# A change to a kernel

A Trainium2 kernel in raw Bass. Each change is traced through the code before it is run; then its result is given, and at the end why.

## The inputs

From the reference program:

~~~python
D_MODEL = 1024
BATCH = 1
SEQ = 256
DEPTH = 2
DEC_BATCH = 8
DEC_SEQ = 8
PAST_LEN = 2048
PAGE_SIZE = 128
D_MIX = D_MODEL
D_A = D_MIX // 2
N_A = 64
H_A = D_A // N_A
D_B = D_MIX - D_A
H_B = 4
DK_B = D_B // H_B
R_W = 64
R_A = 64
R_G = 128
RWKV_COLS = 3 * D_A + R_W + R_A + R_G
MLSTM_COLS = 4 * D_B + 2 * H_B
IN_COLS = RWKV_COLS + MLSTM_COLS
RWKV_SPLITS = [D_A, 2 * D_A, 3 * D_A, 3 * D_A + R_W, 3 * D_A + R_W + R_A]
MLSTM_SPLITS = [2 * D_B, 3 * D_B, 4 * D_B, 4 * D_B + H_B]
CONV_W = 4
CHUNK = 64
D_FF = 2816
ALPHA = (2.0 * DEPTH) ** 0.25
BETA = (8.0 * DEPTH) ** -0.25
LN_EPS = 1e-5
GN_EPS = 64e-5
MH_EPS = 1e-6
kernel_name = 'hymba_rwkv7_mlstm_macaron_deepnorm_step'
~~~

The reference program's inputs, by name, type and shape:

~~~text
x_prompt: float32 [1, 256, 1024]
x_sample: float32 [8, 8, 1024]
state_shift: float32 [2, 8, 1792]
state_wkv: float32 [2, 8, 8, 64, 64]
state_conv: float32 [2, 8, 3, 1024]
state_C: float32 [2, 8, 4, 128, 128]
state_n: float32 [2, 8, 4, 128]
state_m: float32 [2, 8, 4]
ffn1_wg: float32 [2, 1024, 2816]
ffn1_wu: float32 [2, 1024, 2816]
ffn1_wd: float32 [2, 2816, 1024]
ln1_g: float32 [2, 1024]
ln1_b: float32 [2, 1024]
w_in: float32 [2, 1024, 3848]
mu_shift: float32 [2, 1792]
w0: float32 [2, 512]
w2: float32 [2, 64, 512]
a0: float32 [2, 512]
a2: float32 [2, 64, 512]
g2: float32 [2, 128, 512]
k_k: float32 [2, 512]
k_a: float32 [2, 512]
r_k: float32 [2, 8, 64]
gn_g: float32 [2, 512]
gn_b: float32 [2, 512]
conv_w: float32 [2, 4, 1024]
conv_b: float32 [2, 1024]
i_bias: float32 [2, 4]
f_bias: float32 [2, 4]
mh_g: float32 [2, 512]
w_out: float32 [2, 1024, 1024]
ln2_g: float32 [2, 1024]
ln2_b: float32 [2, 1024]
ffn2_wg: float32 [2, 1024, 2816]
ffn2_wu: float32 [2, 1024, 2816]
ffn2_wd: float32 [2, 2816, 1024]
ln3_g: float32 [2, 1024]
ln3_b: float32 [2, 1024]
~~~

## The kernel

This version passes the check below. Parts that the changes do not touch are left out, as marked.

~~~python
import math
from contextlib import ExitStack
import concourse.bass as bass
from concourse import mybir
ALU = mybir.AluOpType
ACT = mybir.ActivationFunctionType
F32 = mybir.dt.float32
F32R = mybir.dt.float32r
AX_X = mybir.AxisListType.X
P = 128
NEG = -1e30
E_HALF = math.exp(-0.5)
class Signal:
    def __init__(self, sem, n, head=0):
        self.sem, self.n, self.head = sem, n, head
    def by(self, L, k):
        return L * self.n + (self.head + k)
def hymba_kernel(nc, I, O):
    DEPTH, DM, FF = I["ffn1_wg"].shape
    TP = I["x_prompt"].shape[1]
    SB, ST, _ = I["x_sample"].shape
    TS = SB * ST
    T = TP + TS
    HA, NA = I["state_wkv"].shape[2:4]
    HB, DK = I["state_C"].shape[2:4]
    CW = I["conv_w"].shape[1]
    DA, DB = HA * NA, HB * DK
    RW = I["w2"].shape[1]
    ALPHA = (2.0 * DEPTH) ** 0.25
    LN_EPS, GN_EPS, MH_EPS = 1e-5, 64e-5, 1e-6
    KSCALE = DK ** -0.5
    KT = DM // P
    NFF = FF // P
# ... lines 34 to 37 left out
    NRW = 3 * NJ + 2
    NQK = 2 * DB // P
    NIN = NQK + 2 * HB + NRW
    TV, TO, TR = NQK, NQK + HB, NQK + 2 * HB
    RCOLS = I["mu_shift"].shape[1]
    GCOL = RCOLS + 4 * DB
    LEAD = CW - 1
    SEG = LEAD + ST
    S0C = LEAD + TP
    W = S0C + SB * SEG
    NTT = 3
    TT = [(0, P), (P, P), (2 * P, TS)]
    assert T == 320 and TP == 2 * P and NA == CH == TS and 2 * NA == P == DK and RW == CH and KT == 8 and ST == 8
# ... lines 51 to 67 stand in the diff
        def sb(name, shape, dt=F32):
            return ctx.enter_context(nc.sbuf_tensor(name, shape, dt))
        def signal(name, n, head=0):
            return Signal(ctx.enter_context(nc.semaphore(name)), n, head)
        raw = sb("raw", [P, RS, KT * P])
        whi = sb("whi", [P, RS, KT * P], F32R)
        wlo = sb("wlo", [P, RS, KT * P], F32R)
        x = sb("x", [P, KT, T])
        with ExitStack() as split:
            xh = split.enter_context(nc.sbuf_tensor("xh", [P, KT, T], F32R))
            xl = split.enter_context(nc.sbuf_tensor("xl", [P, KT, T], F32R))
# ... lines 79 to 102 left out
        with ExitStack() as hidden:
            hh = hidden.enter_context(nc.sbuf_tensor("hh", [P, NFF, T], F32R))
            hl = hidden.enter_context(nc.sbuf_tensor("hl", [P, NFF, T], F32R))
# ... lines 106 to 108 left out
        def area(at, *dims, rows=P, of=scratch):
            n = math.prod(dims)
            assert at + n <= of.shape[1], (at, dims)
# ... lines 112 to 116 left out
        FB = 16000 + RCOLS + 2 * DB
        silu = area(FB, 2, T)
        hval = area(FB + 2 * T, 2, T)
# ... lines 120 to 126 left out
        proj = area(0, NIN, W)
        zflat = z[:, :, :].rearrange("p a b -> p (a b)")
        A0 = NIN * W
# ... lines 130 to 190 left out
        snew = z[:, :, :].rearrange("p a b -> p (a b)")[:, 0:SB * NJ * NA].rearrange(
            "p (b j n) -> p b j n", b=SB, j=NJ)
        s0sum = area(15872, NJ, 2, 2, TS, rows=NA)
        wkv_out = area(0, SB, NJ, 2, NA, rows=NA)
        pwkv_out = area(15872, NJ, 2, NA, rows=NA)
        yr = area(21632, NCH, NJ, NA)
        yc = area(10752, NCH, NJ, NA)
# ... lines 198 to 204 stand in the diff
        ident_ready = signal("ident_ready", 0, 1)
        consts = signal("consts", 0, 1)
        rows_in = signal("rows_in", 0, 16 * NTT)
        x_turned = signal("x_turned", 0, KT)
        x0_ready = signal("x0_ready", 0, KT)
        x0_hi = signal("x0_hi", 0, KT)
        x_ready = signal("x_ready", 3 * KT, KT)
# ... lines 212 to 230 left out
        proj_ready = signal("proj_ready", NIN, RS)
# ... lines 232 to 312 left out
        NSTEP = sum(NLV)
# ... lines 314 to 355 left out
        def seqs(ap):
            s = ap.shape
            names = " ".join(f"q{i}" for i in range(len(s) - 1))
            return ap.rearrange(f"{names} (b t) -> {names} b t", t=ST)
        def hist(ap):
            s = ap.shape
# ... lines 362 to 364 left out
        def bcast(ap, dim, n):
            sh = list(ap.shape)
# ... lines 367 to 395 left out
        def turn(pe, out, src):
            rows = src.shape[0]
            if tuple(src.shape) == (P, P):
                return pe.transpose(out, src, ident[:, :])
            return pe.matmul(out, src, ident[0:rows, 0:rows], start=True, stop=True)
# ... lines 401 to 435 left out
        def tensor_mixers(pe, L):
            pe.wait_ge(proj_ready.sem, proj_ready.by(L, NIN))
            pe.wait_ge(n0_ready.sem, n0_ready.by(L, 1))
            pe.wait_ge(cols_ready.sem, cols_ready.by(L, 1))
            for n in range(NRW):
                src = proj[:, TR + n, S0C - SEG:W].rearrange("p (s t) -> p s t", t=SEG)[:, :, SEG - 1]
                last = pe.transpose(bank[4 + n // 4][0:SB + 1, (n % 4) * P:(n % 4 + 1) * P], src, ident[:, :])
# ... lines 443 to 589 left out
            for c in range(NCH):
# ... lines 591 to 606 left out
                turns = S0_TURNS.get(c, ((), (), ()))
                for b in turns[0]:
# ... lines 609 to 614 left out
                for b in turns[1]:
# ... lines 616 to 634 left out
                for b in turns[2]:
# ... lines 636 to 703 left out
        def copy_ends(act, L):
            act.activation(ends[:, :, :, :], proj[:, 0:NQK, S0C - SEG:W].rearrange(
                "p n (s t) -> p n s t", t=SEG)[:, :, :, SEG - LEAD:SEG], ACT.Copy)
            act.activation(seqs(vs[:, :, :]), hist(proj[:, TV:TO, :])[:, :, :, LEAD:SEG],
                           ACT.Copy).then_inc(ends_ready.sem, 1)
# ... lines 709 to 717 left out
        def copy_ends_out(act, L):
            act.wait_ge(ends_turned.sem, ends_turned.by(L, 1))
            for i in range(2):
                last = act.activation(ctail[:, i * 512:(i + 1) * 512], bank[4 + i][0:LEAD * (SB + 1), :], ACT.Copy)
            last.then_inc(ends_out.sem, 1)
        def copy_keys_values(act, L, n):
            rows = TT[n][1]
            act.wait_ge(kv_turned.sem, kv_turned.by(L, n + 1))
            act.activation(kt[0:rows, n, :, :], bank[4][0:rows, :].rearrange("p (h d) -> p h d", h=HB), ACT.Copy)
            act.activation(va[0:rows, n, :, 0:DK], bank[5][0:rows, :].rearrange("p (h d) -> p h d", h=HB),
                           ACT.Copy).then_inc(kv_ready.sem, 1)
        def copy_gate_columns(act, L):
            act.wait_ge(n0_turned.sem, n0_turned.by(L, 1))
            act.activation(n0[:, :, :], bank[6][:, 0:SB * HB].rearrange("p (b h) -> p b h", b=SB),
                           ACT.Copy).then_inc(n0_ready.sem, 1)
            act.wait_ge(cols_turned.sem, cols_turned.by(L, 1))
            for n in range(NTT):
                rows = TT[n][1]
                src = bank[7][0:rows, n * 4 * HB:(n + 1) * 4 * HB].rearrange("p (q h) -> p q h", q=4)
                act.activation(cols[0:rows, n, 0, :], src[:, 0, :], ACT.Copy)
                last = act.activation(cols[0:rows, n, 1:4, :], src[:, 1:4, :], ACT.Exp)
            last.then_inc(cols_ready.sem, 1)
        def scalar_mixers(act, L):
            act.wait_ge(tail_turned.sem, tail_turned.by(L, 1))
            for i in range(4):
                n = min(512, RCOLS - i * 512)
                last = act.activation(tail[:, i * 512:i * 512 + n], bank[4 + i][0:SB + 1, 0:n], ACT.Copy)
            last.then_inc(tail_ready.sem, 1)
            for n in range(NTT):
# ... lines 747 to 757 left out
                for g in range(2):
                    last = act.activation(num[0:rows, n, 2 * g:2 * g + 2, :], bank[3 + g][0:rows, 0:2 * (DK + 1)]
                                          .rearrange("p (h d) -> p h d", h=2), ACT.Copy)
# ... lines 761 to 772 left out
            act.activation(nrow[:, :], bank[5][0:HB + SB * HB, 0:P], ACT.Copy).then_inc(nrow_ready.sem, 1)
# ... lines 774 to 794 left out
            for j in range(NJ):
                last = act.activation(gg[:, j, :], bank[j][:, 0:T], ACT.Copy)
# ... lines 797 to 807 left out
            for q in range(2):
                part = slice(q * CH, (q + 1) * CH)
                last = act.activation(zv[part, :, :, 1 - q, :], rm[part, 2 * NJ:3 * NJ, :].rearrange(
                    "p j (c t) -> p j c t", t=CH), ACT.Copy)
            last.then_inc(zv_ready.sem, 1)
            act.activation(yb[:, :, :], yb_new[:, :, :], ACT.Copy).then_inc(yb_moved.sem, 1)
            act.wait_ge(ab_ready.sem, ab_ready.by(L, 1))
            act.wait_ge(k_ready.sem, k_ready.by(L, 1))
            for i, (of_v, c) in enumerate(TURNS):
                act.wait_ge(turned.sem, turned.by(L, i + 1))
                act.activation((uv if of_v else bkt)[:, c, :, :, :].rearrange("p j s t -> p (j s t)"),
                               bank[4 + i % 4][:, :], ACT.Copy).then_inc(turned_out.sem, 1)
            for n, (lv, c) in enumerate(LEVELS):
                act.wait_ge(x_mm.sem, x_mm.by(L, n + 1))
                if lv < NLV[c] - 1:
                    last = act.activation(xi[:, c, :, :], bank[2 + n % 2][:, :].rearrange(
                        "p (j s) -> p j s", j=NJ), ACT.Copy)
                if lv:
                    last = act.activation(xti[:, c, :, :], bank[4 + n % 2][:, :].rearrange(
                        "p (j s) -> p j s", j=NJ), ACT.Copy)
                last.then_inc(x_copied.sem, 1)
            for c in range(NCH):
                if c == NPC:
                    act.wait_ge(s0_mm.sem, s0_mm.by(L, 1))
                    for g in range(2):
                        last = act.activation(s0sum[:, 2 * g:2 * g + 2, :, :, :].rearrange("p j q s t -> p (j q s t)"),
                                              bank[6 + g][0:NA, :], ACT.Copy)
                    last.then_inc(s0sum_ready.sem, 1)
                act.wait_ge(r_mm.sem, r_mm.by(L, c + 1))
                act.activation(rsb[:, :, :], bank[0][:, 0:NJ * NA].rearrange("p (j v) -> p j v", j=NJ),
                               ACT.Copy).then_inc(r_ready.sem, 1)
                turns = S0_TURNS.get(c, ((), (), ()))
                for b in turns[0] + turns[1]:
                    act.wait_ge(s0_turned.sem, s0_turned.by(L, b + 1))
                    act.activation(s0[:, b, :, :], bank[4 + b % 2][:, 0:NJ * NA].rearrange("p (j v) -> p j v", j=NJ),
                                   ACT.Copy).then_inc(s0_ready.sem, 1)
                act.wait_ge(y_mm.sem, y_mm.by(L, c + 1))
                act.activation(yr[:, c, :, :], bank[2][:, 0:NJ * NA].rearrange("p (j v) -> p j v", j=NJ),
                               ACT.Copy).then_inc(y_ready.sem, 1)
                for b in turns[2]:
                    act.wait_ge(s0_turned.sem, s0_turned.by(L, b + 1))
                    act.activation(s0[:, b, :, :], bank[4 + b % 2][:, 0:NJ * NA].rearrange("p (j v) -> p j v", j=NJ),
                                   ACT.Copy).then_inc(s0_ready.sem, 1)
# ... lines 851 to 853 left out
            act.activation(xh[:, NJ:KT, :], yb[:, :, :], ACT.Copy).then_inc(mix_hi.sem, 1)
            act.wait_ge(pw_turned.sem, pw_turned.by(L, 1))
            act.activation(pwkv_out[:, :, :, :].rearrange("p j q k -> p (j q k)"), bank[ST_BANKS[0]][0:NA, :],
                           ACT.Copy).then_inc(sw_ready.sem, 1)
            for b in range(SB):
                if b == 3:
                    act.wait_ge(ya_ready.sem, ya_ready.by(L, 1))
                    act.activation(xh[:, 0:NJ, :], ya[:, :, :], ACT.Copy).then_inc(mix_hi.sem, 1)
                act.wait_ge(sw_turned.sem, sw_turned.by(L, b + 1))
                act.activation(wkv_out[:, b, :, :, :].rearrange("p j q k -> p (j q k)"),
                               bank[ST_BANKS[b + 1]][0:NA, :], ACT.Copy).then_inc(sw_ready.sem, 1)
# ... lines 865 to 873 left out
        def gate_sums(dve, L):
# ... lines 875 to 879 left out
            stt(out=row[:, 3, :], in0=row[:, 1, :], scalar=0.0, in1=row[:, 2, :], op0=ALU.min, op1=ALU.subtract)
# ... lines 881 to 883 left out
            tt(row[:, 5, :], row[:, 0, :], row[:, 4, :], ALU.subtract)
# ... lines 885 to 902 left out
            tt(seqs(row[:, 9, TP:T]), per_seq(lim[:, 8:8 + SB]), seqs(m_[:, TP:T]), ALU.subtract)
            stt(out=row[:, 10, :], in0=b_, scalar=-1.0, in1=m_, op0=ALU.mult, op1=ALU.subtract)
            for at in (0, P):
                ts(row[:, 11, at:at + P], g_[:, at:at + P], m_[:, at + P - 1:at + P], None, ALU.subtract)
            tt(seqs(row[:, 11, TP:T]), seqs(g_[:, TP:T]), per_seq(m_[:, TP + ST - 1:T:ST]),
               ALU.subtract).then_inc(rows_ready.sem, 1)
# ... lines 909 to 921 left out
        def vector_mixers(dve, L):
# ... lines 923 to 987 left out
            tt(heads(hc), heads(hc), wide(1), ALU.subtract)
# ... lines 989 to 1020 left out
            cur = proj[:, TR:NIN, :]
# ... lines 1022 to 1058 left out
            tt(e2[:, :, :], cum[:, :, :], lw[:, :, :], ALU.subtract).then_inc(cumx_ready.sem, 1)
# ... lines 1060 to 1137 left out
            tt(hd(yc), hd(yr), st(0), ALU.subtract)
# ... lines 1139 to 1155 left out
            tt(xl[:, NJ:KT, :], yb[:, :, :], xh[:, NJ:KT, :].bitcast(F32), ALU.subtract)
# ... lines 1157 to 1166 left out
            tt(xl[:, 0:NJ, :], ya[:, :, :], xh[:, 0:NJ, :].bitcast(F32), ALU.subtract).then_inc(mix_ready.sem, 1)
        def make_constants(pool):
# ... lines 1169 to 1175 left out
            sel_(out=ident[:, :], in_=ident[:, :], compare_op=ALU.not_equal, fill=1.0, base=0, pattern=[[-1, P]],
# ... lines 1177 to 1182 left out
            for q in range(2):
                part = slice(q * CH, (q + 1) * CH)
                ms(headones[part, part], 1.0)
                for kind in range(2):
                    for incl in range(2):
                        m = scmask[part, kind, incl, :]
                        sel_(out=m, in_=m, compare_op=ALU.is_ge, fill=0.0, base=incl - 1, pattern=[[1, CH]],
# ... lines 1190 to 1195 left out
                sel_(out=bm, in_=bm, compare_op=ALU.is_ge, fill=0.0, base=0, pattern=[[-ST, SB]],
                     channel_multiplier=1)
            for q in range(2):
                part = slice(q * CH, (q + 1) * CH)
                bm = bmask[part, :]
                sel_(out=bm, in_=bm, compare_op=ALU.is_ge, fill=0.0, base=ST - 1, pattern=[[ST, SB]],
                     channel_multiplier=-1)
                for incl in range(2):
                    m = seqs(scmask[part, 1, incl, :])
                    sel_(out=m, in_=m, compare_op=ALU.is_ge, fill=0.0, base=0, pattern=[[-ST, SB], [0, ST]],
                         channel_multiplier=1)
                for lv in range(6):
# ... lines 1208 to 1210 left out
                    sel_(out=m, in_=m, compare_op=ALU.is_ge, fill=0.0, base=-b if lv else 0,
                         pattern=[[-2 * b, n], [0, b]], channel_multiplier=1)
            m = negmask[:, 0, :]
            sel_(out=m, in_=m, compare_op=ALU.is_ge, fill=NEG, base=0, pattern=[[1, P]], channel_multiplier=-1)
            m = negmask[0:TS, 1, 0:TS]
            sel_(out=m, in_=m, compare_op=ALU.is_ge, fill=NEG, base=0, pattern=[[1, TS]], channel_multiplier=-1)
            for h in range(HB):
                m = sel[:, h, :]
                sel_(out=m, in_=m, compare_op=ALU.is_equal, fill=0.0, base=-h, pattern=[[0, P]],
# ... lines 1220 to 1225 left out
            for q in range(2):
                part = slice(q * CH, (q + 1) * CH)
                for lv in range(6):
                    b = 1 << lv
                    m = lvmask[part, lv, :].rearrange("p (g s t) -> p g s t", s=2, t=b)[:, :, int(lv == 0), :]
                    sel_(out=m, in_=m, compare_op=ALU.is_ge, fill=0.0, base=2 * b - 1 if lv else 0,
                         pattern=[[2 * b, CH // (2 * b)], [0, b]], channel_multiplier=-1)
            m = seqs(negmask[0:TS, 1, 0:TS])
            sel_(out=m, in_=m, compare_op=ALU.is_ge, fill=NEG, base=0, pattern=[[-ST, SB], [0, ST]],
                 channel_multiplier=1)
            for q in range(2):
                part = slice(q * CH, (q + 1) * CH)
                for lv in range(6):
                    m = lvmask[part, lv, :]
                    sel_(out=m, in_=m, compare_op=ALU.not_equal, fill=1.0, base=0, pattern=[[-1, CH]],
                         channel_multiplier=1)
            pool.nop().then_inc(consts.sem, 1)
        def start_layer(pool, L):
            at = 0
            lay = lambda w: w[bass.ds(L, 1)]
            for name, n in (("mu_shift", NRW), ("w0", NJ), ("a0", NJ), ("k_k", NJ), ("k_a", NJ), ("r_k", NJ),
                            ("gn_g", NJ), ("gn_b", NJ), ("mh_g", NJ), ("conv_b", NQK), ("conv_w", CW * NQK)):
                w = lay(I[name])
                if name == "r_k":
                    src = w.rearrange("l (j h) n -> (l j) (h n)", h=2)
                elif name == "conv_w":
                    src = w.rearrange("l c (n p) -> (l c n) p", p=P)
                else:
                    src = w.rearrange("l (n p) -> (l n) p", p=P)
                pool.dma_start(vrow1[at:at + n, :], src).then_inc(vrows_in.sem, 16)
# ... lines 1256 to 1264 left out
        def pool_mixers(pool, L):
# ... lines 1266 to 1274 left out
            for q, at in enumerate((0, 32)):
                src = lay(I["w_in"])[:, :, GCOL + q * HB:GCOL + (q + 1) * HB].rearrange(
                    "l (k p) n -> p (l k) n", p=P)
                dma(gatew[:, :, at:at + HB], src).then_inc(gatew_in.sem, 16)
# ... lines 1279 to 1376 left out
            for b in range(SB):
                last = pool.tensor_tensor(s0[:, b, :, :], s0[:, b, :, :],
                                          bcast(dlast[:, :, NPC + b:NPC + b + 1], 2, NA), ALU.mult)
            last.then_inc(s0_decayed.sem, 1)
            pool.wait_ge(sw_ready.sem, sw_ready.by(L, SB + 1))
            carry(pool)
            dma(lay(O["p_wkv"]).rearrange("l b h v k -> v (l b h) k"),
# ... lines 1384 to 1391 stand in the diff
                        body(first + u, i)
            else:
                for u in range(RS * turns):
                    body(first + u, 0)
            for u in range(RS * turns, count):
                body(first + u, 0)
        LN_SUMS = [(bank[4], bank[5]), (bank[0], bank[1]), (bank[4], bank[5])]
        WO_BANKS = (5, 6, 7, 4)
        GROUP = (4, KT - 1, 4)
        @block.sync
        def _(sp):
            tok = [I["x_prompt"][0, 0:P, :], I["x_prompt"][0, P:2 * P, :],
# ... lines 1404 to 1414 stand in the diff
                    def up(p, i):
# ... lines 1416 to 1422 stand in the diff
                            src = wd[bass.ds(L, 1), bass.ds((i * RS + (p - first)) * 2 * P, 2 * P),
                                     half * 4 * P:(half + 1) * 4 * P]
                            load(p, i, src.rearrange("l (k p) n -> p (l k) n", p=P))
                        each(sp, first, NDN, down)
                ffn(U1, I["ffn1_wg"], I["ffn1_wu"], I["ffn1_wd"])
                each(sp, WI, TR, lambda p, i: load(p, i, columns(I["w_in"], (i * RS + (p - WI)) * P + RCOLS)))
                each(sp, WI + TR, NRW, lambda p, i: load(p, i, columns(I["w_in"], (i * RS + (p - WI - TR)) * P)))
                each(sp, WO, KT, lambda p, i: load(p, i, columns(I["w_out"], (i * RS + (p - WO)) * P)))
                ffn(U2, I["ffn2_wg"], I["ffn2_wu"], I["ffn2_wd"])
            for n, (at, rows) in enumerate(TT):
                sp.wait_ge(end_low.sem, n + 1)
                sp.wait_ge(end_high.sem, n + 1)
                dst = (O["y_prompt"][0, at:at + rows, :] if n < 2 else O["y_sample"].rearrange("b t d -> (b t) d"))
                sp.dma_start(dst, xrows[0:rows, n, :]).then_inc(y_out.sem, 16)
            sp.wait_ge(y_out.sem, 16 * NTT)
        def three_passes(pe, out, slot, at, hi, lo, start, stop):
            w_hi, w_lo = whi[:, slot, at:at + P], wlo[:, slot, at:at + P]
            pe.matmul(out, w_hi, hi, start=start, stop=False)
            pe.matmul(out, w_hi, lo, start=False, stop=False)
            return pe.matmul(out, w_lo, hi, start=False, stop=stop)
        @block.tensor
        def _(pe):
            pe.wait_ge(ident_ready.sem, 1)
            pe.wait_ge(rows_in.sem, 16 * NTT)
            for k in range(KT):
                for n, (at, rows) in enumerate(TT):
# ... lines 1449 to 1467 stand in the diff
                def ln_sums_of_group(which):
                    pe.wait_ge(group_ready.sem, group_ready.by(L, which + 1))
                    for out, src in zip(LN_SUMS[which], (zsum, sqsum)):
                        pe.matmul(out[:, 0:T], ones[:, :], src, start=True, stop=False)
                def ln_sums(which):
                    sums = LN_SUMS[which]
                    for o in range(GROUP[which], KT):
# ... lines 1475 to 1479 left out
                def ffn(base, f, which):
                    def up(p, i):
                        d = p - base
                        if d % 2 == 0:
                            pe.wait_ge(up_done.sem, up_done.by(L, f * NFF + (RS // 2) * i + d // 2 - 1))
                        chunk_of_columns(p, i, bank[d % RS][:, 0:T])
                    pe.wait_ge(up_done.sem, up_done.by(L, f * NFF))
                    first_chunks(base, 2 * f, [bank[n][:, 0:T] for n in range(LOOK)])
                    up(base + LOOK, 0)
                    each(pe, base + RS, NUP - RS, up)
                    if f == 0:
                        pe.wait_ge(vrows_in.sem, vrows_in.by(L, 16 * 17))
                        pe.transpose(bank[7][:, 0:NV1], vrow1[0:NV1, :], ident[0:NV1, 0:NV1])
                        pe.transpose(bank[7][:, NV1:NV1 + NV2], vrow2[0:NV2, :],
                                     ident[0:NV2, 0:NV2]).then_inc(vec_turned.sem, 1)
                        pe.wait_ge(vec_ready.sem, vec_ready.by(L, 1))
                    for half in range(2):
                        first = base + NUP + half * NDN
                        banks = [bank[4 * (1 - half) + o][:, 0:T] for o in range(4)]
                        if half:
                            pe.wait_ge(up_done.sem, up_done.by(L, (f + 1) * NFF))
                        def down(p, i, c=None):
                            pe.wait_ge(lo_ready.sem, lo_ready.by(L, RS * i + p + 1))
                            if half == 0:
                                pe.wait_ge(hl_done.sem, hl_done.by(L, f * NFF + 2 * RS * i + 2 * (p - first) + 2))
                            for k2 in range(2):
                                k = 2 * RS * i + 2 * (p - first) + k2
                                for o in range(4):
# ... lines 1508 to 1516 stand in the diff
                            pe.wait_ge(consts.sem, 1)
                            ln_sums_of_group(which)
                        down(first + 2 * RS + 1, 0)
                        down(first + 2 * RS + 2, 0)
                    ln_sums(which)
                ffn(U1, 0, 0)
                pe.wait_ge(hist_in.sem, hist_in.by(L, 32))
# ... lines 1524 to 1528 left out
                def in_tile(p, i):
                    pe.wait_ge(proj_ready.sem, proj_ready.by(L, RS * i + (p - WI) - RS + 1))
                    chunk_of_columns(p, i, bank[(p - WI) % RS][:, 0:T])
                pe.wait_ge(proj_ready.sem, proj_ready.by(L, 0))
                first_chunks(WI, 1, [bank[n][:, 0:T] for n in range(LOOK)])
                in_tile(WI + LOOK, 0)
                each(pe, WI + RS, TR - RS, in_tile)
                for t in range(TR, NIN):
# ... lines 1537 to 1544 left out
                    in_tile(WI + t, 0)
                tensor_mixers(pe, L)
                pe.wait_ge(mix_ready.sem, mix_ready.by(L, 1))
                for p in range(WO, WO + KT):
                    if p == WO:
                        pe.wait_ge(sw_ready.sem, sw_ready.by(L, 4))
                    if p == WO + 3:
                        pe.wait_ge(sw_ready.sem, sw_ready.by(L, SB + 1))
                    if p - WO >= 4:
                        pe.wait_ge(z_ready.sem, z_ready.by(L, KT + p - WO - 3))
                    chunk_of_columns(p, 0, bank[WO_BANKS[(p - WO) % 4]][:, 0:T])
                ln_sums_of_group(1)
                ln_sums(1)
                ffn(U2, 1, 2)
            pe.wait_ge(x_ready.sem, KT + DEPTH * 3 * KT)
            for n, (at, rows) in enumerate(TT):
                for half in range(2):
                    for k in range(4):
                        last = pe.transpose(bank[2 * n + half][0:rows, k * P:(k + 1) * P],
                                            x[:, 4 * half + k, at:at + rows], ident[:, :])
                    last.then_inc(end_turned.sem, 1)
        @block.scalar
        def _(act):
# ... lines 1568 to 1579 stand in the diff
                        act.activation(sq[:, o, :], z[:, o, :], ACT.Square).then_inc(sq_ready.sem, 1)
                def layer_norm(which):
                    act.activation(early, sq[0:1, 0, 0:1], ACT.Ln)
                    act.wait_ge(var_ready.sem, var_ready.by(L, which + 1))
                    act.activation(rstd, var, ACT.Ln)
                    act.drain()
                    act.activation(rstd, rstd, ACT.Exp, scale=-0.5).then_inc(rstd_ready.sem, 1)
                    g0 = V_LN + which * 2 * KT
                    for o in range(KT):
                        act.wait_ge(norm_ready.sem, norm_ready.by(L, which * KT + o + 1))
                        g, b = vec[:, g0 + o:g0 + o + 1], vec[:, g0 + KT + o:g0 + KT + o + 1]
                        act.activation(xh[:, o, :], z[:, o, :], ACT.Identity, scale=g, bias=b).then_inc(
                            xh_ready.sem, 1)
                def ffn(base, f, which, follow):
                    def up(p, i):
                        split_hi(p + LOOK, i)
                        d = p - base
                        if d % 2:
# ... lines 1598 to 1606 stand in the diff
                    each(act, base + NUP + LOOK, NDN, split_hi)
                    squares(0, 4, which)
                    each(act, base + NUP + NDN + LOOK, NDN - LOOK, split_hi)
                    for p in follow:
# ... lines 1611 to 1618 stand in the diff
                               bank[6][:, 0:NRW * SB].rearrange("p (n b) -> p n b", b=SB), ACT.Copy)
                act.activation(hist(proj[:, 0:NQK, :])[:, :, :, 0:LEAD],
                               bank[7][:, 0:NQK * 24].rearrange("p (n b j) -> p n b j", b=SB, j=LEAD),
                               ACT.Copy).then_inc(hist_ready.sem, 1)
                def in_tile(p, i):
                    act.wait_ge(used.sem, used.by(L, RS * i + p + 1))
                    n = RS * i + (p - WI)
                    for dst, src in ((slice(LEAD, LEAD + TP), bank[(p - WI) % RS][:, 0:TP]),
                                     (None, bank[(p - WI) % RS][:, TP:T])):
# ... lines 1628 to 1631 left out
                        if dst:
                            act.activation(tile[:, :, dst].rearrange("p k t -> p (k t)"), src, ACT.Copy)
                        else:
                            out = tile[:, :, S0C:W].rearrange("p k (b t) -> p (k b) t", t=SEG)[:, :, LEAD:SEG]
                            act.activation(out, src.rearrange("p (b t) -> p b t", t=ST), ACT.Copy).then_inc(
                                proj_ready.sem, 1)
                def in_step(p, i):
                    split_hi(p + LOOK, i)
                    in_tile(p, i)
                each(act, WI, TR, in_step)
                for t in range(TR, NIN):
                    split_hi(WI + t + LOOK if t + LOOK < NIN else WO + t + LOOK - NIN)
                    in_tile(WI + t, 0)
# ... lines 1645 to 1650 left out
                    if t == TR + 2:
                        act.wait_ge(conv_ready.sem, conv_ready.by(L, NQK))
                        act.activation(qk[:, :, :], qk[:, :, :], ACT.Silu).then_inc(qk_ready.sem, 1)
                    if t == TR + 3:
                        copy_ends_out(act, L)
                    if t in (TR + 4, TR + 6, TR + 8):
                        copy_keys_values(act, L, (t - TR - 4) // 2)
                    if t == TR + 10:
                        copy_gate_columns(act, L)
                scalar_mixers(act, L)
                for p in range(WO, WO + KT):
# ... lines 1662 to 1668 stand in the diff
                    end_high.sem, 1)
        @block.vector
        def _(dve):
            dve.nop().then_inc(up_done.sem, 2)
            dve.nop().then_inc(proj_ready.sem, RS)
            dve.nop().then_inc(hl_done.sem, 2)
            for k in range(KT):
                dve.wait_ge(x_turned.sem, k + 1)
                dve.tensor_copy(x[:, k, :], bank[k][:, 0:T]).then_inc(x0_ready.sem, 1)
            for k in range(KT):
# ... lines 1679 to 1689 stand in the diff
                        dve.scalar_tensor_tensor(out=z[:, o, :], in0=bank[b0 + (o - first) % 4][:, 0:T], scalar=c,
                                                 in1=x[:, o, :], op0=ALU.mult, op1=ALU.add).then_inc(
                            z_ready.sem, 1)
                def layer_norm(which):
                    dve.wait_ge(stats_ready.sem, stats_ready.by(L, which + 1))
                    dve.tensor_scalar(mean, LN_SUMS[which][0][:, 0:T], 1.0 / DM, None, ALU.mult)
                    dve.drain()
                    dve.tensor_tensor(rstd, mean, mean, ALU.mult)
                    dve.drain()
                    dve.scalar_tensor_tensor(out=var, in0=LN_SUMS[which][1][:, 0:T], scalar=1.0 / DM, in1=rstd,
                                             op0=ALU.mult, op1=ALU.subtract)
# ... lines 1701 to 1703 left out
                    dve.tensor_tensor(z[:, 0:4, :], z[:, 0:4, :],
                                      bcast(mean.rearrange("p (k t) -> p k t", k=1), 1, 4), ALU.subtract)
# ... lines 1706 to 1708 left out
                    for o in range(KT):
                        g, b = vec[:, g0 + o:g0 + o + 1], vec[:, g0 + KT + o:g0 + KT + o + 1]
                        dve.tensor_tensor(z[:, o, :], z[:, o, :], rstd, ALU.mult).then_inc(norm_ready.sem, 1)
                        if o + 4 < KT:
                            dve.tensor_tensor(z[:, o + 4, :], z[:, o + 4, :], mean, ALU.subtract)
                        dve.drain()
                        dve.tensor_scalar(x[:, o, :], z[:, o, :], g, b, ALU.mult, ALU.add).then_inc(xf_ready.sem, 1)
                def ffn(base, f, which, follow):
                    def up(p, i):
                        split_lo(p + LOOK, i)
                        d = p - base
                        if d % 2:
                            s = (d // 2) % 2
                            pair = f * NFF + (RS // 2) * i + d // 2
                            dve.wait_ge(used.sem, used.by(L, RS * i + p + 1))
                            dve.wait_ge(silu_ready.sem, silu_ready.by(L, pair + 1))
                            dve.wait_ge(hl_done.sem, hl_done.by(L, pair - 1))
                            if f == 1 and d == 1:
                                dve.wait_ge(wkv_left.sem, wkv_left.by(L, 32))
# ... lines 1728 to 1737 stand in the diff
                    each(dve, base + NUP + NDN + LOOK, NDN - LOOK, split_lo)
                    for p in follow:
# ... lines 1740 to 1747 stand in the diff
                    split_lo(WI + LOOK + NQK + n)
                    conv(dve, L, n)
                for t in range(TR, NIN):
                    split_lo(WI + t + LOOK if t + LOOK < NIN else WO + t + LOOK - NIN)
                    if t == TR:
                        dve.memset(va[:, :, :, DK:DK + 1], 1.0)
                        dve.tensor_scalar(omu, vec[:, V_MU:V_MU + NRW], -1.0, 1.0, ALU.mult, ALU.add)
                    if t == TR + 1:
                        gate_rows(dve, L)
                    if t == TR + 2:
                        gate_sums(dve, L)
                    if t == TR + 11:
                        weighted_keys(dve, L)
                vector_mixers(dve, L)
                for p in range(WO, WO + KT):
# ... lines 1763 to 1769 stand in the diff
        @block.gpsimd
# ... lines 1771 to 1777 stand in the diff
                        pair = f * NFF + k + 2 * i
                        pool.wait_ge(up_done.sem, up_done.by(L, pair + 1))
                        at = lambda t: (t[:, bass.ds(k + 2 * i, 1), :].rearrange("p k t -> p (k t)"))
                        pool.tensor_tensor(at(hl), hval[:, k % 2, :], at(hh).bitcast(F32), ALU.subtract).then_inc(
                            hl_done.sem, 1)
                    with pool.Fori(0, NFF // 2) as i:
                        one(0, i)
                        one(1, i)
                def group_sums(which):
                    for o in range(1, GROUP[which]):
                        for done, out, src in ((z_ready, zsum, z), (sq_ready, sqsum, sq)):
# ... lines 1789 to 1791 left out
                            last = pool.tensor_tensor(out, src[:, 0, :] if o == 1 else out, src[:, o, :], ALU.add)
                    last.then_inc(group_ready.sem, 1)
                def x_lo(which):
                    for o in range(KT):
                        pool.wait_ge(xh_ready.sem, xh_ready.by(L, which * KT + o + 1))
                        pool.wait_ge(xf_ready.sem, xf_ready.by(L, which * KT + o + 1))
                        pool.tensor_tensor(xl[:, o, :], x[:, o, :], xh[:, o, :].bitcast(F32), ALU.subtract).then_inc(
# ... lines 1799 to 1816 left out
def kernel(**inputs):
# ... lines 1818 to 1821 left out
    arrays, ins, outs = {}, {}, {}
    for name in _INS:
        a = _np.ascontiguousarray(inputs[name])
        arrays[f"in_{name}"] = a
        ins[name] = nc.dram_tensor(f"in_{name}", a.shape, mybir.dt.from_np(a.dtype), kind="ExternalInput").ap()
    for name, like in _OUTS:
        shape = list(inputs[like].shape)
        if name.startswith("p_"):
            shape[1] = inputs["x_prompt"].shape[0]
        outs[name] = nc.dram_tensor(f"out_{name}", shape, F32, kind="ExternalOutput").ap()
    hymba_kernel(nc, ins, outs)
    r = _run(nc, [arrays], core_ids=[0])
    return tuple(r.results[0][f"out_{name}"] for name, _ in _OUTS)
~~~

## The check

Each version is built for the chip and then run in the instruction-level simulator with its race detector on. The run must end, and the outputs must be finite and agree with the reference within bounds. A version can fail by a data race, a semaphore race, a deadlock, NaN or inf, wrong values, a read of memory that it has not written, or a refusal by the build. The simulator fills memory that was never written with NaN and refuses most reads of bytes that still belong to an earlier tile.

## Change 1, to the kernel above

~~~diff
--- before.py
+++ after.py
@@ -51,17 +51,11 @@
     RS = 4
     NUP, NDN = 2 * NFF, NFF // 2
     FFN = NUP + 2 * NDN
-    up4 = lambda n: -(-n // RS) * RS
     U1 = 0
-    WI = up4(FFN)
-    WO = WI + up4(NIN)
+    WI = U1 + FFN
+    WO = WI + NIN
     U2 = WO + KT
-    NPOS = U2 + up4(FFN)
-    PADS = [(U1 + FFN, WI), (WI + NIN, WO), (U2 + FFN, NPOS)]
-    REAL = [p for p in range(NPOS) if not any(a <= p < b for a, b in PADS)]
-    steps_of = {p: 1 + sum(b - a for a, b in PADS if a == p + 1) for p in REAL}
-    loads_before = {p: sum(q % RS == p % RS and q < p for q in REAL) for p in REAL}
-    slot_loads = [sum(p % RS == s for p in REAL) for s in range(RS)]
+    NPOS = U2 + FFN
     LOOK = 3
     assert NUP % RS == 0 and NDN == 2 * RS + 3 and NIN == 7 * RS + 2
     with ExitStack() as ctx:
@@ -198,7 +192,7 @@
         ysq = area(12032, NCH, NJ, NA)
         ya = area(13312, NJ, T)
         bank = [ctx.enter_context(nc.psum_tensor(f"bank{i}", [P, 512], F32)) for i in range(8)]
-        raw_in = [signal(f"raw_in{s}", 16 * slot_loads[s]) for s in range(RS)]
+        raw_in = [signal(f"raw_in{s}", 0) for s in range(RS)]
         hi_ready = signal("hi_ready", NPOS)
         lo_ready = signal("lo_ready", NPOS)
         used = signal("used", NPOS)
@@ -1384,8 +1378,10 @@
                 pwkv_out[:, :, :, :].rearrange("v j q k -> v (j q) k")).then_inc(wkv_left.sem, 16)
             dma(lay(O["s_wkv"]).rearrange("l b h v k -> v (l b h) k"),
                 wkv_out[:, :, :, :, :].rearrange("v b j q k -> v (b j q) k")).then_inc(wkv_left.sem, 16)
+        def slot_of(L, p):
+            return (L * NPOS + p) % RS
         def each(eng, first, count, body):
-            turns = (count - (steps_of[first + count - 1] > 1)) // RS
+            turns = count // RS
             if turns > 1:
                 with eng.Fori(0, turns) as i:
                     for u in range(RS):
@@ -1404,11 +1400,13 @@
                    I["x_sample"].rearrange("b t d -> (b t) d")]
             for n, (_, rows) in enumerate(TT):
                 sp.dma_start(xrows[0:rows, n, :], tok[n]).then_inc(rows_in.sem, 16)
-            with sp.Fori(0, DEPTH) as L:
+            for L in range(DEPTH):
                 def load(p, i, src):
-                    dst = raw[:, p % RS, :].rearrange("p (k n) -> p k n", n=src.shape[-1])
-                    sp.wait_ge(lo_ready.sem, lo_ready.by(L, RS * i + max(0, p - RS + 1)))
-                    sp.dma_start(dst, src).then_inc(raw_in[p % RS].sem, 16)
+                    slot = slot_of(L, p)
+                    dst = raw[:, slot, :].rearrange("p (k n) -> p k n", n=src.shape[-1])
+                    if L or p >= RS:
+                        sp.wait_ge(lo_ready.sem, lo_ready.by(L, RS * i + p - RS + 1))
+                    sp.dma_start(dst, src).then_inc(raw_in[slot].sem, 16)
                 def columns(w, col, n=P):
                     return w[bass.ds(L, 1), :, bass.ds(col, n)].rearrange("l (k p) n -> p (l k) n", p=P)
                 def ffn(base, wg, wu, wd):
@@ -1416,7 +1414,9 @@
                         d = p - base
                         src = columns(wg if d % 2 == 0 else wu, (i * (RS // 2) + d // 2) * P)
                         load(p, i, src)
-                    each(sp, base, NUP, up)
+                    for p in range(base, base + RS):
+                        up(p, 0)
+                    each(sp, base + RS, NUP - RS, up)
                     for half in range(2):
                         first = base + NUP + half * NDN
                         def down(p, i):
@@ -1449,19 +1449,19 @@
                     last = pe.transpose(bank[k][:, at:at + rows], xrows[0:rows, n, k * P:(k + 1) * P],
                                         ident[0:rows, 0:rows])
                 last.then_inc(x_turned.sem, 1)
-            with pe.Fori(0, DEPTH) as L:
+            for L in range(DEPTH):
                 def chunk_of_columns(p, i, out):
                     pe.wait_ge(lo_ready.sem, lo_ready.by(L, RS * i + p + 1))
                     for k in range(KT):
-                        last = three_passes(pe, out, p % RS, k * P, xh[:, k, :], xl[:, k, :], k == 0, k == KT - 1)
-                    last.then_inc(used.sem, steps_of[p])
+                        last = three_passes(pe, out, slot_of(L, p), k * P, xh[:, k, :], xl[:, k, :], k == 0, k == KT - 1)
+                    last.then_inc(used.sem, 1)
                 def first_chunks(base, which, outs):
                     for n in range(LOOK):
                         pe.wait_ge(lo_ready.sem, lo_ready.by(L, base + n + 1))
                     for k in range(KT):
                         pe.wait_ge(x_ready.sem, x_ready.by(L, KT * (which - 1) + k + 1))
                         for n in range(LOOK):
-                            last = three_passes(pe, outs[n], (base + n) % RS, k * P, xh[:, k, :], xl[:, k, :],
+                            last = three_passes(pe, outs[n], slot_of(L, base + n), k * P, xh[:, k, :], xl[:, k, :],
                                                 k == 0, k == KT - 1)
                             if k == KT - 1:
                                 last.then_inc(used.sem, 1)
@@ -1508,9 +1508,9 @@
                                     hid = lambda t: (t[:, k, :] if isinstance(i, int) else
                                                      t[:, bass.ds(k, 1), :].rearrange("p k t -> p (k t)"))
                                     last = three_passes(
-                                        pe, banks[o], p % RS, (4 * k2 + o) * P, hid(hh), hid(hl),
+                                        pe, banks[o], slot_of(L, p), (4 * k2 + o) * P, hid(hh), hid(hl),
                                         p == first and k2 == 0, p == first + NDN - 1 and k2 == 1)
-                            last.then_inc(used.sem, steps_of[p])
+                            last.then_inc(used.sem, 1)
                         down(first, 0)
                         each(pe, first + 1, 2 * RS, down)
                         if half:
@@ -1568,12 +1568,13 @@
             for k in range(KT):
                 act.wait_ge(x0_ready.sem, k + 1)
                 act.activation(xh[:, k, :], x[:, k, :], ACT.Copy).then_inc(x0_hi.sem, 1)
-            with act.Fori(0, DEPTH) as L:
+            for L in range(DEPTH):
                 def split_hi(p, i=0):
-                    act.wait_ge(raw_in[p % RS].sem, raw_in[p % RS].by(L, 16 * (i + loads_before[p] + 1)))
-                    act.wait_ge(used.sem, used.by(L, RS * i + max(0, p - RS + 1)))
-                    act.activation(whi[:, p % RS, :], raw[:, p % RS, :], ACT.Copy).then_inc(
-                        hi_ready.sem, steps_of[p])
+                    slot = slot_of(L, p)
+                    act.wait_ge(raw_in[slot].sem, 16 * (i + (L * NPOS + p) // RS + 1))
+                    if L or p >= RS:
+                        act.wait_ge(used.sem, used.by(L, RS * i + p - RS + 1))
+                    act.activation(whi[:, slot, :], raw[:, slot, :], ACT.Copy).then_inc(hi_ready.sem, 1)
                 def squares(first, last, which):
                     for o in range(first, last):
                         act.wait_ge(z_ready.sem, z_ready.by(L, which * KT + o + 1))
@@ -1598,9 +1599,11 @@
                             pair = (RS // 2) * i + d // 2
                             act.wait_ge(used.sem, used.by(L, RS * i + p))
                             act.wait_ge(up_done.sem, up_done.by(L, f * NFF + pair - 1))
-                            act.activation(silu[:, (d // 2) % 2, :], bank[d - 1][:, 0:T], ACT.Silu).then_inc(
+                            act.activation(silu[:, (d // 2) % 2, :], bank[(d - 1) % RS][:, 0:T], ACT.Silu).then_inc(
                                 silu_ready.sem, 1)
-                    each(act, base, NUP, up)
+                    for p in range(base, base + RS):
+                        up(p, 0)
+                    each(act, base + RS, NUP - RS, up)
                     if f == 0:
                         act.wait_ge(vec_turned.sem, vec_turned.by(L, 1))
                         act.activation(vec[:, :], bank[7][:, 0:NV1 + NV2], ACT.Copy).then_inc(vec_ready.sem, 1)
@@ -1611,8 +1614,9 @@
                         split_hi(p)
                     squares(4, KT, which)
                     layer_norm(which)
-                for p in range(LOOK):
-                    split_hi(p)
+                if L == 0:
+                    for p in range(LOOK):
+                        split_hi(p)
                 ffn(U1, 0, 0, range(WI, WI + LOOK))
                 act.wait_ge(hist_turned.sem, hist_turned.by(L, 1))
                 act.activation(hist(proj[:, TR:NIN, :])[:, :, :, LEAD - 1],
@@ -1662,7 +1666,7 @@
                     split_hi(p + LOOK)
                     squares(p - WO, p - WO + 1, 1)
                 layer_norm(1)
-                ffn(U2, 1, 2, [])
+                ffn(U2, 1, 2, range(NPOS, NPOS + LOOK) if L + 1 < DEPTH else [])
             for n, (_, rows) in enumerate(TT):
                 act.wait_ge(end_turned.sem, 2 * n + 2)
                 act.activation(xrows[0:rows, n, 4 * P:8 * P], bank[2 * n + 1][0:rows, :], ACT.Copy).then_inc(
@@ -1679,11 +1683,12 @@
                 dve.wait_ge(x0_hi.sem, k + 1)
                 dve.tensor_tensor(xl[:, k, :], x[:, k, :], xh[:, k, :].bitcast(F32), ALU.subtract).then_inc(
                     x_ready.sem, 1)
-            with dve.Fori(0, DEPTH) as L:
+            for L in range(DEPTH):
                 def split_lo(p, i=0):
+                    slot = slot_of(L, p)
                     dve.wait_ge(hi_ready.sem, hi_ready.by(L, RS * i + p + 1))
-                    dve.tensor_tensor(wlo[:, p % RS, :], raw[:, p % RS, :], whi[:, p % RS, :].bitcast(F32),
-                                      ALU.subtract).then_inc(lo_ready.sem, steps_of[p])
+                    dve.tensor_tensor(wlo[:, slot, :], raw[:, slot, :], whi[:, slot, :].bitcast(F32),
+                                      ALU.subtract).then_inc(lo_ready.sem, 1)
                 def residual(first, last, which, c, b0, done):
                     for o in range(first, last):
                         dve.wait_ge(used.sem, used.by(L, done(o)))
@@ -1728,10 +1733,12 @@
                             k = (RS // 2) * i + d // 2
                             out = (hh[:, k, :] if isinstance(i, int) else
                                    hh[:, bass.ds(k, 1), :].rearrange("p k t -> p (k t)"))
-                            dve.tensor_tensor(out, silu[:, s, :], bank[d][:, 0:T], ALU.mult)
-                            dve.tensor_tensor(hval[:, s, :], silu[:, s, :], bank[d][:, 0:T], ALU.mult).then_inc(
+                            dve.tensor_tensor(out, silu[:, s, :], bank[d % RS][:, 0:T], ALU.mult)
+                            dve.tensor_tensor(hval[:, s, :], silu[:, s, :], bank[d % RS][:, 0:T], ALU.mult).then_inc(
                                 up_done.sem, 1)
-                    each(dve, base, NUP, up)
+                    for p in range(base, base + RS):
+                        up(p, 0)
+                    each(dve, base + RS, NUP - RS, up)
                     c = 0.5 / ALPHA
                     each(dve, base + NUP + LOOK, NDN, split_lo)
                     residual(0, 4, which, c, 4, lambda o: base + NUP + NDN)
@@ -1740,8 +1747,9 @@
                         split_lo(p)
                     residual(4, KT, which, c, 0, lambda o: base + FFN)
                     layer_norm(which)
-                for p in range(LOOK):
-                    split_lo(p)
+                if L == 0:
+                    for p in range(LOOK):
+                        split_lo(p)
                 ffn(U1, 0, 0, range(WI, WI + LOOK))
                 each(dve, WI + LOOK, NQK, split_lo)
                 for n in range(NQK):
@@ -1763,7 +1771,7 @@
                     split_lo(p + LOOK)
                     residual(p - WO, p - WO + 1, 1, 1.0 / ALPHA, WO_BANKS[(p - WO) % 4], lambda o: WO + o + 1)
                 layer_norm(1)
-                ffn(U2, 1, 2, [])
+                ffn(U2, 1, 2, range(NPOS, NPOS + LOOK) if L + 1 < DEPTH else [])
             for n, (_, rows) in enumerate(TT):
                 dve.wait_ge(end_turned.sem, 2 * n + 1)
                 dve.tensor_copy(xrows[0:rows, n, 0:4 * P], bank[2 * n][0:rows, :]).then_inc(end_low.sem, 1)
@@ -1771,7 +1779,7 @@
         def _(pool):
             make_constants(pool)
             pool.wait_ge(x_turned.sem, KT)
-            with pool.Fori(0, DEPTH) as L:
+            for L in range(DEPTH):
                 start_layer(pool, L)
                 def hidden_lo(f):
                     def one(k, i):
~~~

### Trace

1. Hunks in order.
- Constants: the padding goes (`up4`, `PADS`, `steps_of`, `loads_before`, `slot_loads`); `WI`, `WO`, `U2`, `NPOS` change.
- `raw_in`: per-layer stride becomes 0.
- `slot_of` is added; the turn count in `each` becomes `count // RS`.
- sync: `L` is unrolled in Python; `load` picks slot and semaphore by `slot_of`; the first four `up` steps are peeled.
- tensor: slots of `whi`/`wlo` come from `slot_of`; `used` rises by 1 per position.
- scalar: `split_hi` slots and waits; `silu` source is `bank[(d - 1) % RS]`; peel; preload only at L=0; `follow` gets NPOS..NPOS+2 in layer 0.
- vector: the same for `split_lo`, with `bank[d % RS]`.
- gpsimd: Python loop over `L`.

2. Numbers. NFF=22, so NUP=44, NDN=11, FFN=66. NJ=4, NRW=14, NQK=8, HB=4, so NIN=30 and TR=16. New WI=66, WO=96, U2=104, NPOS=170. All three asserts hold (44%4=0, 11=2*4+3, 30=7*4+2). 170%4=2, so layer 1 begins at slot 2, which is why `slot_of(L, p)` is needed. The eight banks and the SBUF tensors keep their sizes.

3. Does a slot stay fixed inside a hardware loop? A body in `each` receives position `first+u` and trip i, meaning position first+u+4i. Adding 4i leaves the residue mod 4 unchanged, so a Python-int slot is right on every trip, in both layers.

4. Does `each` cover every position once? For 40 there are 10 turns and no rest; for 16, 4 turns; for 14, 3 turns and rest 12, 13; for 11, 2 turns and rest 8, 9, 10; for 8, 2 turns. Scalar's NDN-LOOK=8 at base+58 formerly excluded the padded last step; now two turns cover base+58..65, each worth one increment. Nothing is skipped.

5. Are raw loads counted correctly? The wait is `16 * (i + (L * NPOS + p) // RS + 1)`. For global q in slot q%4, q//4 loads precede it in that slot. q=0 gives slot 0, 16. q=66, i=2 is position 74: 16*(2+16+1)=304, and 74//4+1=19 loads. q=170 gives slot 2, 16*43=688; loads 2, 6, ..., 170 number 43. q=339 gives slot 3, 16*85. Correct. DMA completions are not FIFO and increments from two DMAs could mix if they shared a semaphore in flight. Here the next load into a slot waits for `lo_ready` of the previous occupant, whose split waited for its full count. So one DMA at most is in flight per `raw_in[s]`.

6. Is the reload of `raw` ordered behind its readers? Position q waits for `lo_ready` >= q-3, the subtraction of q-4. At L=1, p=0: 170+0-3=167, position 166, slot 2; the new load is slot 2. That subtraction waited for `hi_ready` of 166, so the scalar read is also finished. At L=0, p=0..3 no earlier occupant exists, and the `if L or p >= RS` guard skips them. The guard would misjudge p<4 inside a loop with i>0, but the peel runs 0..3 with i=0, and the loop starts at base+4.

7. `whi` and `wlo` overwrites: `split_hi` waits `used.by(L, RS*i + p - RS + 1)`. For q=170 issued as L=0, p=170: 167, the matmuls of position 166. For q=173, issued as L=1, p=3: 170+0=170, position 169, slot 1, and `slot_of(1,3)`=173%4=1. `split_lo` follows `hi_ready` q+1, so it inherits that order. `used` now counts one per position: `first_chunks` gives three increments, the other chunks one each, and each `down` one. The next layer base is exactly 170.

8. Are splits made in exact order, without gap or repeat? U2 in layer 0: `up` splits 107..150 (base+3..46), then 151..161, then 162..169, then `follow` 170, 171, 172. In layer 1 the preload is skipped under `if L == 0` and the first `up` splits p=3, that is 173. Both engines match. PE reads `slot_of(1, n)` = 2, 3, 0 for n=0..2; the splits under L=0 used `slot_of(0,170..172)` = 2, 3, 0. In layer 1 `follow` is empty, so no load is awaited that sync never issues. For U1 `follow` is 66..68, and `in_step` starts at 69.

9. Can the early splits deadlock? Splitting 172 requires `used` 169, position 168=base+64, `down(first + 2*RS + 1, 0)`. PE reaches it after `ln_sums_of_group(2)`, which needs group sums of chunks 0..3. Scalar has issued `squares(0, 4, which)` and vector `residual(0, 4, ...)` before `follow`; neither depends on the late splits. The load of 172 needs `lo_ready` 169, position 168's split, which vector issues before `follow`. Sync reaches the layer 1 loads without waiting for layer-norm output. No cycle.

10. Peeled `up`, banks and values. PE writes `bank[d % RS]`. For d=5 scalar reads bank 0 and vector bank 1; for d=7, banks 2 and 3; all match. Hidden index k=2i+d//2 covers 0, 1 in the peel, then 2..21 for i=0..9. The silu slot (d//2)%2 alternates 0, 1, agreeing with pool's `k % 2`. PE's d=4, i=0 waits `up_done.by(.., 1)`, pair 0 finished; `hl_done.by(L, pair - 1)` keeps its two-step lag. `d == 1` now runs once, before the first `hh` write of f=1, which is what protects the `wkv_left` source. Weight columns are (2i+d//2)*P: 2 and 3 at i=0, 20 and 21 at i=9.

11. PSUM at the layer change: layer 1 first chunks write banks 0..2, last read by `residual(4, KT)`. PE waits `x_ready` = 24+8-8+1=25 first, a value of layer 0's last norm, which comes after that residual through `var_ready`, `xh_ready` and `x_lo`. Ordering intact. `residual` waits base+55 and base+66: 170 in U2, reached by exact single increments, no longer by a padded one.

12. Final WO stretch: `split_hi(p + LOOK)` for p=96..103 covers 99..106; U2's `up` starts at 107. PE reads 96..103 with `slot_of`. The conv stretch on vector covers WI+3+8=77 onward after `each(dve, WI + LOOK, NQK, ...)` gives 69..76; for NQK=8 that ends at 84, and t=16 begins at 66+16+3=85. Contiguous.

13. Python-int `L` in `bass.ds(L, 1)` and in `by` gives constants or a sum with a loop value, both of which other lines already form. Whether left-out lines name a removed constant or a `raw` slot cannot be told; nothing printed does.

14. Weighing: no printed line leads to a fault. The riskiest access is the layer 1 load into raw slot 2 while layer 0 finishes, closed by `sp.wait_ge(lo_ready.sem, lo_ready.by(L, RS * i + p - RS + 1))` at 167, with `slot_of(0,170)` equal to `slot_of(1,0)`. The forecast is that the version passes; the remaining doubt lies in left-out lines.

Verdict before the run: it passes the check (chance of passing: 88 in 100).

### Result

The version passed the check.

## Why change 1 passed

A near version failed with a data race:

~~~text
RaceCondition: Single-core race (core 0)
WRITE(whi) without proper synchronization with prior op READ(whi) which is PE instruction #98, but this WRITE is only synchronized with PE instructions through #96.
Prior Instruction I-1293 :  PE Matmult out=[dt.float32@bank3_set:[[512, 128], [1, 320]]] in=[dt.float32r@xl_set:[[2560, 128], [1, 320]], dt.float32r@whi_set+3072:[[4096, 128], [1, 128]]] start_tensor_calc=False stop_tensor_calc=False tile_size=(128, 128) tile_position=(0, 0) 
[cut]
~~~

From that version to this one:

~~~diff
--- before.py
+++ after.py
@@ -1600,7 +1600,9 @@
                             act.wait_ge(used.sem, used.by(L, RS * i + p))
                             act.wait_ge(up_done.sem, up_done.by(L, f * NFF + pair - 1))
-                            act.activation(silu[:, (d // 2) % 2, :], bank[d - 1][:, 0:T], ACT.Silu).then_inc(
+                            act.activation(silu[:, (d // 2) % 2, :], bank[(d - 1) % RS][:, 0:T], ACT.Silu).then_inc(
                                 silu_ready.sem, 1)
-                    each(act, base, NUP, up)
+                    for p in range(base, base + RS):
+                        up(p, 0)
+                    each(act, base + RS, NUP - RS, up)
                     if f == 0:
                         act.wait_ge(vec_turned.sem, vec_turned.by(L, 1))
@@ -1732,8 +1734,10 @@
                             out = (hh[:, k, :] if isinstance(i, int) else
                                    hh[:, bass.ds(k, 1), :].rearrange("p k t -> p (k t)"))
-                            dve.tensor_tensor(out, silu[:, s, :], bank[d][:, 0:T], ALU.mult)
-                            dve.tensor_tensor(hval[:, s, :], silu[:, s, :], bank[d][:, 0:T], ALU.mult).then_inc(
+                            dve.tensor_tensor(out, silu[:, s, :], bank[d % RS][:, 0:T], ALU.mult)
+                            dve.tensor_tensor(hval[:, s, :], silu[:, s, :], bank[d % RS][:, 0:T], ALU.mult).then_inc(
                                 up_done.sem, 1)
-                    each(dve, base, NUP, up)
+                    for p in range(base, base + RS):
+                        up(p, 0)
+                    each(dve, base + RS, NUP - RS, up)
                     c = 0.5 / ALPHA
                     each(dve, base + NUP + LOOK, NDN, split_lo)
~~~

The easiest place to break is the new guard in `split_hi`: `if L or p >= RS:`. It tests only the Python position, while the real position is `p` plus `RS * i`. In layer 0 a body traced with `p` below 4 has no `used` wait on any trip.

The near version kept `each(act, base, NUP, up)`. For `base` 0 its first body calls `split_hi(p + LOOK, i)` with position 3, so the guard drops the wait. Trip i=1 then splits position 7 into slot 3 of `whi` without `used` having reached 4. The message fits: the unordered earlier read is a PE Matmult on `whi_set+3072`, slot 3 (3 * 1024), writing `bank3_set`, which is chunk d=3. The counts fit too: 24 transposes and the 72 matmuls of chunks 0 to 2 make 96, which is what `used` at 3 covers, and #98 is the second matmul of chunk 3. The part of the message shown does not print the writing instruction, but the only printed line that writes `whi` is the one in `split_hi`, and its first write to slot 3 after that read is the split of position 7.

The passing version peels positions 0 to 3 with i=0. The loop body starts at `base + RS`, so its smallest split is position 7, and `used.by(L, RS * i + p - RS + 1)` is emitted as 4 + 4i. Splits 0 to 3 have no earlier occupant. The old kernel was safe because its wait was unconditional, with `max(0, p - RS + 1)` plus `RS * i`. The deciding rule comes from the code and the message. No chip run is shown.

The trace in hindsight. The forecast was right. The nearest step is step 6: "The guard would misjudge p<4 inside a loop with i>0", closed by the peel. It says this of `load` only. Step 7 quotes the `used` wait but checks positions 170 and 173, never the same guard in `split_hi` at L=0, where the near version failed; step 10 treats the peel as a matter of banks and the hidden index. Recounted: 167 and 170 for the `used` waits, 19, 43 and 85 loads, splits 107 to 172, x_ready 25 all stand. Step 13 rested on left-out lines, and the pass settles that doubt for the build and simulator.

To carry over. When a wait is put under a Python test on a position that a hardware loop advances, check every body traced with a position that fails the test: the wait is absent on all its trips, so where a later trip needs it, those positions must be peeled with i=0 or the wait made unconditional as in the old kernel, on each engine that has the guard.
